# A change to a kernel

A Trainium2 kernel in Tile. Each change is traced through the code before it is run; then its result is given, and at the end why.

## The inputs

From the reference program:

~~~python
D_MODEL = 1024
BATCH = 1
SEQ = 1024
DEPTH = 1
GRID_W = 64
CTX_LEN = 256
HEAD_DIM = 64
N_Q_HEADS = 8
N_KV_HEADS = 2
GROUP = N_Q_HEADS // N_KV_HEADS
WINDOW = 128
BLOCK = 128
ROPE_THETA = 10000.0
N_FOURIER_GROUPS = 4
FOURIER_GROUP_CH = 128
FOURIER_W = N_FOURIER_GROUPS * FOURIER_GROUP_CH
Q_W = N_Q_HEADS * HEAD_DIM
KV_W = N_KV_HEADS * HEAD_DIM
IN_W = Q_W + 2 * KV_W + FOURIER_W + 2 * D_MODEL
D_FF = 2816
CONV_WIDTH = 3
EPS = 1e-6
NEG = -1e30
kernel_name = "hybrid_swa_fnet_convffn_dit_block"
_drawn_inputs = setup_inputs
def setup_inputs(seed: int = 0) -> dict:
    key = jax.random.key(seed)
    ks = jax.random.split(key, 19)
    f32 = jnp.float32
    D = D_MODEL
    def nrm(k, shape, s):
        return jax.random.normal(k, shape, f32) * s
    return {
        'x': nrm(ks[0], (BATCH, SEQ, D), 1.0),
        'c': nrm(ks[1], (BATCH, D), 1.0),
        'ctx': nrm(ks[2], (BATCH, CTX_LEN, D), 1.0),
        'c_ctx': nrm(ks[3], (D,), 1.0),
        'w_mod': nrm(ks[4], (DEPTH, D, 6 * D), 0.5 * D ** -0.5),
        'b_mod': nrm(ks[5], (DEPTH, 6 * D), 0.01),
        'g_pre1': 1.0 + nrm(ks[6], (DEPTH, D), 0.05),
        'g_post1': 1.0 + nrm(ks[7], (DEPTH, D), 0.05),
        'g_pre2': 1.0 + nrm(ks[8], (DEPTH, D), 0.05),
        'g_post2': 1.0 + nrm(ks[9], (DEPTH, D), 0.05),
        'w_in': nrm(ks[10], (DEPTH, D, IN_W), D ** -0.5),
        'sink': nrm(ks[11], (DEPTH, N_Q_HEADS), 0.5),
        'w_pa': nrm(ks[12], (DEPTH, Q_W, D), Q_W ** -0.5),
        'w_pf': nrm(ks[13], (DEPTH, FOURIER_W, D), FOURIER_W ** -0.5),
        'w_out': nrm(ks[14], (DEPTH, D, D), D ** -0.5),
        'w_up': nrm(ks[15], (DEPTH, D, 2 * D_FF), D ** -0.5),
        'conv_w': nrm(ks[16], (DEPTH, CONV_WIDTH, D_FF), CONV_WIDTH ** -0.5),
        'conv_b': nrm(ks[17], (DEPTH, D_FF), 0.01),
        'w_down': nrm(ks[18], (DEPTH, D_FF, D), D_FF ** -0.5),
    }
def setup_inputs(seed=0):
    import zlib
    import numpy as np
    out = dict(_drawn_inputs(seed))
    spreads = {}
    factors = {'b_mod': 3.678,
     'g_pre1': 3.364,
     'g_post1': 3.702,
     'g_pre2': 2.998,
     'g_post2': 3.798,
     'sink': 64.0,
     'conv_b': 28.297}
    for name, (base, spread) in spreads.items():
        noise = np.random.default_rng([zlib.crc32(name.encode()), seed]).standard_normal(out[name].shape)
        drawn = base * np.exp(spread * noise) if base else spread * noise
        out[name] = __import__('jax').numpy.asarray(drawn.astype(out[name].dtype))
    for name, factor in factors.items():
        out[name] = (out[name] * factor).astype(out[name].dtype)
    return out
~~~

## The kernel

This version passes the check below. Parts that the changes do not touch are left out, as marked.

~~~python
import math
from contextlib import ExitStack
import numpy as np
import concourse.bass as bass
import concourse.tile as tile
from concourse import mybir
from concourse._compat import with_exitstack
F = mybir.dt.float32
R = mybir.dt.float32r
AF = mybir.ActivationFunctionType
ALU = mybir.AluOpType
AX = mybir.AxisListType
P = 128
D = 1024
# ... lines 15 to 17 left out
KT = D // P
NH, NKV, HD, GRP = 8, 2, 64, 4
FF = 2816
# ... lines 21 to 30 left out
def block_kernel(ctx: ExitStack, tc: tile.TileContext, t: dict, out: bass.AP, dbg: dict):
    nc = tc.nc
    PSUM = bass.MemoryType.PSUM
    def pool(name, bufs=1, side=None, space=None):
# ... lines 35 to 39 left out
        return tc.alloc_tile_pool(name=name, bufs=bufs, reuse_waits="tile", **kw) if space != bass.MemoryType.DRAM else tc.alloc_tile_pool(name=name, bufs=bufs, space=space)
# ... lines 41 to 45 left out
    def s(name, dtype=F):
        return spool.tile([P, 512], dtype, tag="s", name=name, bufs=40)
    load = nc.sync.dma_start
    store = nc.sync.dma_start
    copy = nc.scalar.copy
    def tt(out, a, b, op, eng=None):
        return (eng or nc.vector).tensor_tensor(out=out, in0=a, in1=b, op=op)
    def add(out, a, b, eng=None):
        return tt(out, a, b, ALU.add, eng)
    def sub(out, a, b, eng=None):
        return tt(out, a, b, ALU.subtract, eng)
    def mul(out, a, b, eng=None):
        return tt(out, a, b, ALU.mult, eng)
    def split(hi, lo, src, lo_eng=None):
        copy(hi, src)
        sub(lo, src, fbits(hi), lo_eng)
    def mm3(ps, a, b, start, stop):
        (ah, al), (bh, bl) = a, b
        nc.tensor.matmul(ps, ah, bh, start=start, stop=False, skip_group_check=True)
        nc.tensor.matmul(ps, ah, bl, start=False, stop=False, skip_group_check=True)
        nc.tensor.matmul(ps, al, bh, start=False, stop=stop, skip_group_check=True)
    ident = const.tile([P, P], F, name="ident")
    load(out=ident, in_=t["ident"])
    ones = const.tile([P, P], F, name="ones")
    nc.vector.memset(ones, 1.0)
    vec = const.tile([P, VROWS], F, name="vec")
    sv = const.tile([P, 16], F, name="sv")
    ax = const.tile([P, 2, KT], F, name="ax")
    sx = const.tile([P, 2, KT], F, name="sx")
    a2 = const.tile([P, KT], F, name="a2")
    s2 = const.tile([P, KT], F, name="s2")
# ... lines 77 to 79 left out
    sga_d, sgf_d = dscr("sga_d", [D, S]), dscr("sgf_d", [D, S])
    mf_d = dscr("mf_d", [D, S])
    x1_d = dscr("x1_d", [S, D])
    gt_d = dscr("gt_d", [2, P, D])
    small = pool("small", 1, side="left")
    def tiny(name, n, bufs=4, dtype=F):
        return small.tile([P, n], dtype, tag=f"ty{n}", name=name, bufs=bufs)
    def rstd_of(parts, name, fill=None):
        v = tiny(f"v{name}", 1, 16)
        add(v, parts[:, 0:1], parts[:, 1:2])
        nc.vector.tensor_scalar(out=v, in0=v, scalar1=1.0 / D, scalar2=EPS, op0=ALU.mult, op1=ALU.add)
# ... lines 91 to 97 left out
        nc.vector.scalar_tensor_tensor(out=n1, in0=r, scalar=v, in1=r, op0=ALU.mult, op1=ALU.mult)
        nc.vector.tensor_scalar(out=n1, in0=n1, scalar1=-0.5, scalar2=1.5, op0=ALU.mult, op1=ALU.add)
        r2 = tiny(f"r2{name}", 1, 16)
        mul(r2, r, n1)
        return r2
    def rstd_steps(parts, name):
        v, sq, r, n1, r2 = (tiny(f"{n}{name}", 1, 16) for n in ("v", "sq", "r", "n1", "r2"))
        def one():
            add(v, parts[:, 0:1], parts[:, 1:2])
            nc.vector.tensor_scalar(out=v, in0=v, scalar1=1.0 / D, scalar2=EPS, op0=ALU.mult, op1=ALU.add)
            nc.scalar.activation(out=sq, in_=v, func=AF.Sqrt)
        def two():
            nc.vector.reciprocal(out=r, in_=sq)
            nc.vector.scalar_tensor_tensor(out=n1, in0=r, scalar=v, in1=r, op0=ALU.mult, op1=ALU.mult)
            nc.vector.tensor_scalar(out=n1, in0=n1, scalar1=-0.5, scalar2=1.5, op0=ALU.mult, op1=ALU.add)
            mul(r2, r, n1)
        return one, two, r2
    def transpose8(xn, psf, name):
        res = []
        for kh in range(2):
            pt = psf(f"pt{name}{kh}")
            for k in range(4):
                nc.tensor.transpose(pt[:, k * P:(k + 1) * P], xn[kh][:, k * P:(k + 1) * P], ident)
            res.append(pt)
        return res
    MOV = {"P1": "B11", "P2": "B21", "P3": "B22", "P4": "T4n", "P5": "T1", "P6": "T2", "P7": "T3"}
    OPS = ("B11", "B21", "T2", "T1", "T3", "T4n", "B22")
    def hb_tiles(hp, ops, n, ta="ha", tb="hb"):
        res = {}
        for o in ops:
            a = [hp.tile([P, 3, 512], R, tag=ta, name=f"{o}a{i}", bufs=n) for i in range(2)]
            b = [hp.tile([P, 1, 512], R, tag=tb, name=f"{o}b{i}", bufs=n) for i in range(2)]
            res[o] = list(zip(a, b))
        return res
    def hb_puts(hb, o, srcs, eng=None):
        for i, ks in ((0, slice(0, 3)), (1, slice(3, 4))):
            for c, src in srcs.items():
                split(*(x[i][:, :, c * P:(c + 1) * P] for x in hb[o]), src.rearrange("p (k n) -> p k n", k=4)[:, ks, :], eng)
    def hb_part(hb, o, cs, k0, k1, eng=None):
        for c, src in cs.items():
            for i, (a, b) in enumerate(((0, 3), (3, 4))):
                a, b = max(a, k0), min(b, k1)
                if a < b:
                    split(*(x[i][:, a - 3 * i:b - 3 * i, c * P:(c + 1) * P] for x in hb[o]),
                          src[:, a * P:b * P].rearrange("p (k n) -> p k n", n=P), eng)
    def moving(hb):
        return {o: [[a[:, 0, :], a[:, 1, :], a[:, 2, :], b[:, 0, :]] for a, b in hb[o]] for o in hb}
    START = [(j, p) for p in ("P1", "P2", "P5", "P6", "P7") for j in range(3)] + [(0, "P4"), (0, "P3")]
    STA = {"P1": "A11", "P2": "A12", "P3": "S4", "P4": "A22", "P5": "S1", "P6": "S2", "P7": "S3"}
    BANK = {"P1": "X", "P6": "X", "P7": "X", "P4": "X", "P5": "Y", "P3": "Y", "P2": "Z"}
    FIRST = {"P1", "P5", "P2"}
    def wino_items(n, start=()):
        items = list(start)
        for i in range(n + 1):
            for p in ("P1", "P2", "P4", "P3", "P6", "P5", "P7"):
                j = i - 1 if p in ("P4", "P3") else i
# ... lines 154 to 161 stand in the diff
            ld, _, nm, _, nk = pairs[j]
            parts = ld[p]
            w = nk * P
            if len(parts) == 1:
                st[j][STA[p]] = s(f"r{p}_{nm}")[:, :w]
                load(out=st[j][STA[p]], in_=parts[0])
                return
            if 2 * w <= 512:
                both = s(f"b{p}_{nm}", R)
                st[j][p] = both[:, :w], both[:, w:2 * w]
            else:
                st[j][p] = s(f"h{p}_{nm}", R)[:, :w], s(f"l{p}_{nm}", R)[:, :w]
            for x, src in zip(st[j][p], parts):
                load(out=fbits(x), in_=src)
        def do_load(j, keys=("A11", "A21", "A12", "A22")):
            ld, _, nm, _, nk = pairs[j]
            for k in keys:
                if k not in st[j]:
                    st[j][k] = s(f"{k}_{nm}")[:, :nk * P]
                    ld(k, st[j][k])
        def do_add(j, o):
            d, nm, w = st[j], pairs[j][2], pairs[j][4] * P
            if o in d:
# ... lines 185 to 200 stand in the diff
            nm, w = pairs[j][2], pairs[j][4] * P
            st[j][p] = (s(f"h{p}_{nm}", R)[:, :w], s(f"l{p}_{nm}", R)[:, :w])
            split(*st[j][p], st[j][STA[p]], eng)
            if not ready(j):
                rest(j)
        def rest(j):
            if "P1" in st[j] and "S3" in st[j]:
                do_add(j, "S2")
                if "P2" in st[j]:
                    do_add(j, "S4")
        def do_mm(j, p, ks=None):
            d, (_, _, nm, hb, nk) = st[j], pairs[j]
            b = BANK[p]
            if p in FIRST and not (ks and ks[0]):
                d[b] = psf(f"{b}_{nm}")
            hi, lo = d[p]
            bh, bl = hb[MOV[p]]
            for k in ks or range(nk):
                mm3(d[b], (hi[:, k * P:(k + 1) * P], lo[:, k * P:(k + 1) * P]), (bh[k], bl[k]),
                    p in FIRST and k == 0, k == nk - 1)
        def do_evac(j, p):
            d, ev, nm = st[j], pairs[j][1], pairs[j][2]
            if p in ("P1", "P6", "P7"):
                d["s" + p] = s(f"sn{p}_{nm}")
                copy(d["s" + p], d["X"])
            q = {"P2": (11, "Z", "sP1"), "P3": (12, "Y", "sP6"), "P4": (21, "X", None), "P7": (22, "Y", "sP7")}.get(p)
            return ev(q[0], d[q[1]], d.get(q[2])) if q else None
        def do_hi(j, p):
            if p in st[j] or ("half", p) in st[j]:
                return
            nm, w = pairs[j][2], pairs[j][4] * P
            st[j]["half", p] = (s(f"h{p}_{nm}", R)[:, :w], s(f"l{p}_{nm}", R)[:, :w])
            copy(st[j]["half", p][0], st[j][STA[p]])
        def do_lo(j, p):
            if p in st[j]:
                return
            st[j][p] = hi, lo = st[j].pop(("half", p))
            sub(lo, st[j][STA[p]], fbits(hi))
# ... lines 239 to 243 left out
        def flush(k):
            fns = due.pop(k, [])
            for fn in fns:
                for n, f in fn() or ():
                    if n:
                        at_item(k + n, f)
                    else:
                        fns.append(f)
        def ahead(k):
            for i in range(k + 1, min(k + 12, m)):
                j, p = items[i]
                if ready(j):
                    if i <= k + (9 if len(pairs[j][0][p]) == 1 else 6) and (j, p) not in seen["l"]:
# ... lines 257 to 261 left out
            for i in range(k + 1, min(k + 6, m)):
                j = items[i][0]
                if not ready(j) and j not in seen["a"]:
                    seen["a"].add(j)
                    do_add(j, "S1")
                    do_add(j, "S3")
                    rest(j)
            for n, fn in ((4, do_lo), (5, do_hi)):
                for i in range(k + 1, min(k + n, m)):
                    if fn is do_lo and ("half", items[i][1]) not in st[items[i][0]] and items[i][1] not in st[items[i][0]]:
                        do_hi(*items[i])
                    fn(*items[i])
        def run2(k0, k1):
            for k in range(k0, k1):
                for h in hooks.get(k, ()):
# ... lines 277 to 279 left out
                j, p = items[k]
                do_mm(j, p)
                d, ev, nm = st[j], pairs[j][1], pairs[j][2]
                if p in ("P1", "P6", "P7"):
                    d["s" + p] = s(f"sn{p}_{nm}")
                    copy(d["s" + p], d["X"])
                    if ready(j):
                        at_item(k + 1, lambda ev=ev, q={"P1": 11, "P6": 12, "P7": 22}[p], x=d["s" + p]: ev(q, None, x))
                q = {"P2": (11, "Z", "sP1"), "P3": (12, "Y", "sP6"), "P4": (21, "X", None), "P7": (22, "Y", "sP7")}.get(p)
# ... lines 289 to 292 left out
        m = len(items)
        def lead(k):
            for ahead, what in ((11, "l"), (5, "a"), (3, "c")):
                if 0 <= k + ahead < m:
                    j, p = items[k + ahead]
# ... lines 298 to 302 left out
                    elif j not in seen[what]:
# ... lines 304 to 306 left out
                        else:
                            do_add(j, "S1")
                            do_add(j, "S3")
                            rest(j)
        def main(k):
            do_mm(*items[k])
            with tc.high_priority(offset=300):
                post[k + 1] = do_evac(*items[k])
            after(k)
        def after(k):
            for fn in later.pop(k, ()):
                fn()
            if post.get(k):
                fn = post.pop(k)()
                if fn:
                    later.setdefault(k + 2, []).append(fn)
        def run(k0, k1):
            for k in range(k0, k1):
                for h in hooks.get(k, ()):
                    h()
                lead(k)
                if k >= 0:
                    main(k)
            if k1 == m:
                after(m)
        def mm(k, ks=None):
            do_mm(*items[k], ks)
        def evac(k, late=False):
            post[k + 1] = do_evac(*items[k])
            if not late:
                after(k)
        def evac2(k):
            do_evac(*items[k])
        if slots:
            return run2, ahead, flush, due, do_load, do_conv, do_add, mm, evac2, st
        return run, lead, main, do_load, do_conv, do_add, mm, evac, after, st
    psA = pool("psA", 1, space=PSUM)
    def ps(name):
        return psA.tile([P, 512], F, tag="ps", name=name, bufs=8)
    for r0 in range(0, VROWS, P):
        nr = min(P, VROWS - r0)
        vt = s(f"vt{r0}")
        load(out=vt[:nr, :P], in_=t["vecs"][r0:r0 + nr, :])
        pv = ps(f"pv{r0}")
        nc.tensor.transpose(pv[:, :nr], vt[:nr, :P], ident[:nr, :nr])
        copy(vec[:, r0:r0 + nr], pv[:, :nr])
    nc.scalar.activation(out=sv, in_=vec[:, VC:VC + 16], func=AF.Sigmoid)
    nc.scalar.activation(out=small.tile([P, 1], F, name="warm"), in_=sv[:, 0:1], func=AF.Sqrt, scale=0.0)
    mul(sv, sv, vec[:, VC:VC + 16])
    hbp = pool("hb1", 1, side="right")
    hb = hb_tiles(hbp, ("B11", "T1"), 4, "ga", "gb")
    misc = pool("miscW", 1, side="left")
    sv32 = misc.tile([P, KT, 32], F, name="sv32")
    nc.vector.memset(sv32, 0.0)
    nc.vector.tensor_copy(sv32[:, :, 0:2], sv.rearrange("p (c k) -> p k c", c=2))
    sel = misc.tile([P, 2], F, name="sel")
    nc.vector.tensor_reduce(out=sel, in_=ident.rearrange("p (g c) -> p c g", g=4)[:, 0:2, :], op=ALU.add, axis=AX.X)
    x_in = t["x"]
    w_mod = t["w_mod"]
    hraw = {}
    def wm_load(k, c0):
        wm = misc.tile([P, 512], F, tag="wm", name=f"wm{c0}_{k}", bufs=6)
        load(out=wm, in_=w_mod[k * P:(k + 1) * P, c0:c0 + 512])
        return wm
    xs, wms = {}, {}
    junk = misc.tile([P, 512], F, tag="junk", name="junk")
    def x_load(tk):
        xs[tk] = [s(f"x{tk}{i}") for i in range(2)]
        for i in range(2):
            load(out=xs[tk][i], in_=x_in[tk * P:(tk + 1) * P, i * 512:(i + 1) * 512])
    def wm_quarter(a, q, k):
        load(out=a.rearrange("p (w c) -> p w c", w=2),
             in_=w_mod[k * P:(k + 1) * P, :2 * D].rearrange("p (w c) -> p w c", w=2)[:, :, q * 256:(q + 1) * 256])
    def wm_stage(q):
        for k in range(KT):
            i = q % 2 * 8 + k
            if i == 15:
                a = misc.tile([P, 512], F, tag="wm", name=f"wm{q}", bufs=6)
            else:
                if i % 3 == 0:
                    st_.append(hbp.tile([P, 3, 512], F, tag="ha", name=f"ws{q}{i}", bufs=10))
                a = st_[-1][:, i % 3, :]
            wms[q, k] = a
            wm_quarter(a, q, k)
    st_ = []
    def x_square(tk):
        if tk % 2 == 0:
            xss[tk] = tiny(f"ss{tk}", 4, 16)
        ss = xss[tk - tk % 2]
        for i in range(2):
            nc.scalar.activation(out=junk, in_=xs[tk][i], func=AF.Square, accum_out=ss[:, tk % 2 * 2 + i:tk % 2 * 2 + i + 1])
    xss, xr_ = {}, {}
    def x_norm(tk, fill=()):
# ... lines 400 to 406 left out
        nc.vector.tensor_scalar(out=v, in0=v, scalar1=1.0 / D, scalar2=EPS, op0=ALU.mult, op1=ALU.add)
# ... lines 408 to 410 left out
        mul(n1, r, r)
        mul(n1, n1, v)
        between()
        nc.vector.tensor_scalar(out=n1, in0=n1, scalar1=-0.5, scalar2=1.5, op0=ALU.mult, op1=ALU.add)
        mul(r, r, n1)
        for t_ in range(2):
            xr_[tk + t_] = r[:, t_:t_ + 1]
        for f in fill:
            f()
    def x_scale(tk, h, eng):
        if eng is None:
            nc.scalar.activation(out=xs[tk][h], in_=xs[tk][h], func=AF.Identity, scale=xr_[tk])
        else:
            eng.tensor_scalar(out=xs[tk][h], in0=xs[tk][h], scalar1=xr_[tk], scalar2=1.0, op0=ALU.mult, op1=ALU.mult)
    def affine(out, src, kh, eng, ks):
        for k in ks:
            a, b = ax[:, 0, kh * 4 + k:kh * 4 + k + 1], sx[:, 0, kh * 4 + k:kh * 4 + k + 1]
            o, i = out[:, k * P:(k + 1) * P], src[:, k * P:(k + 1) * P]
            if eng is None:
                nc.scalar.activation(out=o, in_=i, func=AF.Identity, scale=a, bias=b)
            else:
                eng.tensor_scalar(out=o, in0=i, scalar1=a, scalar2=b, op0=ALU.mult, op1=ALU.add)
    def x_turn(tk):
        pt[tk] = transpose8(xs[tk], ps, f"x{tk}")
    pt = {}
# ... lines 436 to 448 stand in the diff
        for k in ks:
            g = k % 4 * 32
            nc.tensor.matmul(modp[q][g:g + 32, :], sv32[:, k, :], wms[q, k], start=k < 4, stop=k >= 4, skip_group_check=True)
    def mod_copy(q):
        rows = s(f"mc{q}")
        nc.vector.tensor_copy(rows, modp[q])
        modp[q] = rows
    def mod_turn(q):
        pm = ps(f"pm{q}")
        for i in range(4):
            nc.tensor.matmul(pm[:, 2 * i:2 * i + 2], modp[q][:, i * P:(i + 1) * P], sel, start=True, stop=True)
        modp[q] = pm
    def mod_vec(q):
        k0, ks = 2 * q, slice(2 * q, 2 * q + 2)
        for c in range(2):
            add(sx[:, c, ks], modp[q][:, c:4:2], vec[:, VSH1 + k0:VSH1 + k0 + 2])
            add(ax[:, c, ks], modp[q][:, 4 + c:8:2], vec[:, VSC1 + k0:VSC1 + k0 + 2])
            nc.vector.scalar_tensor_tensor(out=ax[:, c, ks], in0=ax[:, c, ks], scalar=1.0, in1=vec[:, VG1 + k0:VG1 + k0 + 2],
                                           op0=ALU.add, op1=ALU.mult)
    w_in = t["w_in"]
    ropet = [[misc.tile([P, 512], F, tag=f"rope{i}{h}", name=f"rope{i}{h}") for h in range(2)] for i in range(2)]
    def rope_load():
        for i in range(2):
            for h in range(2):
                load(out=ropet[i][h], in_=t["rope"][i, :, h * 512:(h + 1) * 512])
    SWAP = [(i + 16) % 32 for i in range(32)]
    def w_quads(w, c1, c2):
        def ld(key, q):
            c, kh = (c1, c2)[int(key[1]) - 1], int(key[2]) - 1
            load(out=q.rearrange("p (k c) -> p k c", k=4),
                 in_=w[kh * 512:(kh + 1) * 512, c:c + P].rearrange("(k p) c -> p k c", p=P))
        return ld
    def raw_evac(post, name):
        def ev(q, pst, sn):
            d = s(f"c{q}_{name}")
            if sn is None:
                copy(d, pst)
# ... lines 486 to 489 left out
    def rope_split(src, h, name, dst, r):
        sh = s(f"sh{name}")
        nc.vector.stream_shuffle(sh, src, SWAP)
        mul(sh, sh, ropet[1][h], nc.gpsimd)
        mul(src, src, ropet[0][h])
        add(src, src, sh, nc.gpsimd)
        def done():
            hi, lo = s(f"rh{name}", R), s(f"rl{name}", R)
            split(hi, lo, src)
            for d, part in zip(dst, (hi, lo)):
                store(out=d[r:r + P, h * 512:(h + 1) * 512], in_=fbits(part))
        return done
# ... lines 502 to 512 left out
            store(out=(sga_d, sgf_d)[m][j * P:(j + 1) * P, h * 512:(h + 1) * 512], in_=d)
        return post
    ft = {}
    def post_f(j):
        def post(m, h, d):
            ft[j + m, h] = d
        return post
    mov = moving(hb)
    def w_in_pair(c1, c2, post, nm):
        return (w_quads(w_in, c1, c2), raw_evac(post, nm), nm, mov, 4)
    def g_pair(j):
        return w_in_pair(GA0 + j * P, GF0 + j * P, post_g(j), f"g{j}")
    pairs = []
    for j in range(6):
        pairs.append(g_pair(j))
        if j == 2:
            pairs.append(w_in_pair(K0, V0, post_kv, "kv"))
        if j in (2, 4):
            pairs.append(w_in_pair(Q0 + (j - 2) * P, Q0 + (j - 1) * P, post_q(j - 2), f"q{j - 2}"))
    pairs += [w_in_pair(F0 + j * P, F0 + (j + 1) * P, post_f(j), f"f{j}") for j in (0, 2)]
    pairs += [g_pair(j) for j in (6, 7)]
    items = wino_items(len(pairs), START)
    hooks = {}
# ... lines 536 to 556 stand in the diff
            else:
                add(a2[:, ks], pc[:, :4], vec[:, VSC2 + h * 4:VSC2 + h * 4 + 4])
# ... lines 559 to 586 stand in the diff
        ss = tiny(f"css{i}", 2, 8)
        for h in range(2):
            load(out=xt[h], in_=t["ctx"][i * P:(i + 1) * P, h * 512:(h + 1) * 512])
            junk = s(f"jc{i}{h}")
            nc.scalar.activation(out=junk, in_=xt[h], func=AF.Square, accum_out=ss[:, h:h + 1])
        r = rstd_of(ss, f"c{i}")
        for h in range(2):
            nc.vector.tensor_scalar_mul(xt[h], xt[h], r)
        cxt[i] = xt
    def ctx_turn(i):
        for kh, pt in enumerate(transpose8(cxt[i], ps, f"c{i}")):
            for k in range(4):
                kk = kh * 4 + k
                if i == 0 and k % 2 == 0:
                    hcr[kk // 2] = s(f"hcr{kk // 2}")
                o = (kk % 2) * L + i * P
                o, a, b = hcr[kk // 2][:, o:o + P], ax[:, 1, kk:kk + 1], sx[:, 1, kk:kk + 1]
                if kh == 0:
                    nc.scalar.activation(out=o, in_=pt[:, k * P:(k + 1) * P], func=AF.Identity, scale=a, bias=b)
                else:
                    nc.vector.tensor_scalar(out=o, in0=pt[:, k * P:(k + 1) * P], scalar1=a, scalar2=b, op0=ALU.mult, op1=ALU.add)
    def ctx_split():
# ... lines 609 to 615 left out
    def fold_group(g):
# ... lines 617 to 622 left out
        sub(tu[:, g:g + 1], pt_[:, o:o + 1], pt_[:, o + 1:o + 2])
        sub(tu2[:, g:g + 1], pt_[:, o + 2:o + 3], pt_[:, o + 3:o + 4])
# ... lines 625 to 627 left out
        sub(fo[:, 1:], f0[:, 1:], f1[:, :0:-1], nc.gpsimd)
# ... lines 629 to 631 left out
        for w, src in enumerate((fe, fo)):
            d = s(f"fd{g}{w}")
            for e, op in enumerate((add, sub) if w == 0 else (sub, add)):
# ... lines 635 to 639 left out
            fold[g].append(d)
    NI = len(items)
    where = {it: k for k, it in enumerate(items)}
    NP = len(pairs)
    for g in range(4):
        at(where[NP - 4 + g // 2, "P3"] + 2 + g % 2, lambda g=g: fold_group(g))
    at(NI - 14, lambda: ctx_norm(0))
    at(NI - 13, lambda: ctx_norm(1))
    at(NI - 10, lambda: ctx_turn(0))
    at(NI - 8, lambda: ctx_turn(1))
    at(NI - 6, ctx_split)
    vT, dtr = [], {}
    def late_loads(i):
        if i == 0:
            c128.append(s("c128"))
            load(out=c128[0][:, :2 * P], in_=t["dftc"])
            alt.append(s("alt"))
            load(out=alt[0], in_=t["alt"].to_broadcast([P, 512]))
        elif i == 1:
            for j in range(4):
                wkv[j] = s(f"wkv{j}")
                load(out=wkv[j].rearrange("p (k c) -> p k c", k=2),
                     in_=w_in[j * 256:(j + 1) * 256, K0:K0 + 256].rearrange("(k p) c -> p k c", p=P))
        elif i == 2:
            for j in range(4):
                wr = wkv[j]
                wkv[j] = (s(f"wkvh{j}", R), s(f"wkvl{j}", R))
                split(*wkv[j], wr)
        elif i == 3:
            for h in range(2):
                vT.append(s(f"vT{h}"))
                load(out=vT[h], in_=v_d[:, h * 512:(h + 1) * 512])
        else:
            for j in range(2):
                dtr[0, j] = s(f"dt0{j}")
                load(out=dtr[0, j], in_=t["dft"][0, j * P:(j + 1) * P, :])
# ... lines 676 to 682 stand in the diff
        wm_stage(0)
        wm_stage(1)
        for j in range(3):
            pre(j, ("A11",))
        wm_stage(2)
        wm_stage(3)
        x_load(4)
        x_load(5)
        pre(0, ("A12",))
        x_load(6)
        x_load(7)
        pre(1, ("A12",))
        pre(2, ("A12",))
        for j in range(3):
            pre(j, ("A21", "A22"))
        rope_load()
        hb.update(hb_tiles(hbp, [o for o in OPS if o not in hb], 10))
        mov.update(moving(hb))
        for tk in range(2):
            x_square(tk)
        x_norm(0)
        for tk in range(2, 4):
            x_square(tk)
        for tk in range(2):
            for i in range(2):
                x_scale(tk, i, nc.vector)
        x_turn(0)
        x_turn(1)
        x_norm(2)
        mod_rows(0, range(4))
        for tk in range(2, 4):
            for i in range(2):
                x_scale(tk, i, nc.vector)
        x_raw(0)
        x_raw(1)
        x_turn(2)
        x_turn(3)
        x_raw(2)
        x_raw(3)
        mod_rows(0, range(4, 8))
# ... lines 723 to 755 stand in the diff
                nc.tensor.transpose(p_[:, k * P:(k + 1) * P], xs[tk][kh][:, k * P:(k + 1) * P], ident)
# ... lines 757 to 854 stand in the diff
            lead(k)
            evac(k)
        for k in range(15, 17):
            lead(k)
            mm(k)
            evac(k)
    run(17, NI - 5)
    with tc.manual_schedule():
        lead(NI - 5)
        lead(NI - 4)
        mm(NI - 5)
        evac(NI - 5)
        for i in range(3, 5):
            late_loads(i)
        late_loads(2)
        mm(NI - 4)
        mm(NI - 3)
        evac(NI - 3)
        pkv = [ps(f"pkv{m}") for m in range(2)]
        for j in range(4):
            wh, wl = wkv[j]
            for k in range(2):
# ... lines 877 to 881 left out
        ptu = ps("ptu")
# ... lines 883 to 886 left out
        misc.release()
        hbp.release()
        mid = pool("mid", 1, side="right")
        miscA = pool("miscA", 1, side="left")
        def m2(name, dtype=F):
            return mid.tile([P, 512], dtype, tag="m", name=name, bufs=28)
        def mp(name, w, dtype=F):
            return mid.tile([P, 640], dtype, tag="p", name=name, bufs=12)[:, :w]
        def m4(name, dtype=F):
            return mid.tile([P, 1024], dtype, tag="l", name=name, bufs=6)
# ... lines 897 to 906 left out
        for kv in range(NKV):
            kt_ = m4(f"kst{kv}", R)
            load(out=fbits(kt_[0:64, :]), in_=kh_d[kv * 64:(kv + 1) * 64, :])
            load(out=fbits(kt_[64:128, :]), in_=kl_d[kv * 64:(kv + 1) * 64, :])
            kst.append(kt_)
        mask = miscA.tile([P, 1152], F, tag="mask", name="mask")
        load(out=mask, in_=t["mask"])
        snk = miscA.tile([P, NH], F, tag="snk", name="snk")
        load(out=snk, in_=t["sink"].to_broadcast([P, NH]))
# ... lines 916 to 919 left out
        copy(vcT[:, :L], pkv[1][:, :L])
# ... lines 921 to 923 left out
        for kv in range(NKV):
            load(out=fbits(kc[0:64, kv * L:(kv + 1) * L]), in_=fbits(kcs[kv * 64:(kv + 1) * 64, :L]))
            load(out=fbits(kc[64:128, kv * L:(kv + 1) * L]), in_=fbits(kcs[kv * 64:(kv + 1) * 64, L:]))
        for j in range(2):
            dtr[1, j] = s(f"dt1{j}")
            load(out=dtr[1, j], in_=t["dft"][1, j * P:(j + 1) * P, :])
        nsnk = miscA.tile([P, NH], F, tag="nsnk", name="nsnk")
        nc.vector.tensor_scalar_mul(nsnk, snk, -1.0)
        after(NI - 2)
        evac(NI - 2)
        after(NI - 1)
        evac(NI - 1)
        after(NI)
        psA.release()
    psB = pool("psB", 1, space=PSUM)
    def ps1(name, tag="ps", bufs=2):
        return psB.tile([P, 512], F, tag=tag, name=name, bufs=bufs)
    vst = {}
    def v_stack(i, src):
        pv = ps1(f"pvs{i}", "pt")
# ... lines 944 to 948 left out
        copy(hi[:, :, 0, :], pvv)
        sub(hi[:, :, 1, :], pvv, fbits(hi[:, :, 0, :]))
# ... lines 951 to 953 left out
    def dft_chan(g):
        chan[g] = []
        for w in range(2):
            pa_ = ps1(f"pab{g}{w}", "pt")
# ... lines 958 to 961 left out
            chan[g].append((hi, lo))
    pqs = {}
    def dft_pos(g, wide=False):
        if wide:
            pp = psB.tile([P, 1024], F, tag="ss", name=f"ppq{g}", bufs=2)
# ... lines 967 to 974 left out
    def dft_out(g):
# ... lines 976 to 978 left out
        for w, e in ((0, 0), (1, 1)):
            cs = slice(e * 256, e * 256 + 256)
            m = 4 + 4 * w + g
            nc.vector.scalar_tensor_tensor(out=tmp[:, cs], in0=alt[:, :256], scalar=tuo[:, m:m + 1], in1=pq[w][:, cs], op0=ALU.mult, op1=ALU.add)
        sub(o0[:, 0::2], tmp[:, :256], pq[1][:, :256])
        sub(o0[:, 1::2], pq[0][:, 256:], tmp[:, 256:])
# ... lines 985 to 1001 left out
    class Unit:
# ... lines 1003 to 1040 left out
        def turn(self, j):
            pp = ps1(f"pp{self.nm}{j}", "pt")
            for g in range(GRP):
                nc.tensor.transpose(pp[:, g * P:(g + 1) * P], self.pt[g][:, j * P:(j + 1) * P], ident)
            self.parts[j] = (m2(f"ph{self.nm}{j}", R), m2(f"pl{self.nm}{j}", R))
            split(*self.parts[j], pp)
# ... lines 1047 to 1054 left out
        def fold(self):
# ... lines 1056 to 1058 left out
            c0 = (self.b % 4) * P
# ... lines 1060 to 1065 left out
        load(out=raw.rearrange("p (k c) -> p k c", k=4), in_=w[:, j * P:(j + 1) * P].rearrange("(k p) c -> p k c", p=P))
        return raw
    def merge_w(w, j, nm, eng=nc.gpsimd, raw=None):
# ... lines 1069 to 1226 left out
    def ps(name):
        return psC.tile([P, 512], F, tag="ps", name=name, bufs=8)
# ... lines 1229 to 1239 left out
        load(out=raw, in_=t["w_out"][k * P:(k + 1) * P, h * 512:(h + 1) * 512])
        if h == 0:
            if k == 0:
                w0 = [hbl.tile([P, 3, 512], R, tag="ha", name=f"w0a{i}", bufs=4)[:, j, :] for i in range(4) for j in range(3)]
                w0s.extend(w0 + [hbl.tile([P, 1, 512], R, tag="hb", name=f"w0b{i}", bufs=4)[:, 0, :] for i in range(4)])
# ... lines 1245 to 1256 left out
    yp, ry, pt = {}, {}, {}
    for h in range(2):
        load(out=G1[h], in_=gt_d[0, :, h * 512:(h + 1) * 512])
    def y_mm(tk, h, ks=range(KT)):
# ... lines 1261 to 1274 left out
    def y_norm(tk, n, fill=()):
# ... lines 1276 to 1303 left out
        eng.tensor_scalar(out=zn[tk, h], in0=xr[tk][h], scalar1=ry[tk, 1], scalar2=1.0, op0=ALU.mult, op1=ALU.mult)
    def y_turn(tk):
        pt[tk] = transpose8([zn[tk, h] for h in range(2)], ps, f"z{tk}")
        for kh in range(2):
            h2[tk, kh] = s(f"h2{tk}{kh}")
    def y_affine(tk, kks, eng):
        for kk in kks:
            kh, c = kk // 4, slice(kk % 4 * P, kk % 4 * P + P)
# ... lines 1312 to 1316 left out
    for tk in range(NT):
# ... lines 1318 to 1325 left out
    CH = [(0, HF % 3)] + [(c, 3) for c in range(HF % 3, HF, 3)]
# ... lines 1327 to 1348 left out
    def up_pair(i, f):
        gt = {}
        def finish():
# ... lines 1352 to 1356 left out
            def conv():
                nc.vector.scalar_tensor_tensor(out=tb, in0=u[:, 0:1024], scalar=cw[0], in1=tb, op0=ALU.mult, op1=ALU.add)
                nc.vector.scalar_tensor_tensor(out=tb, in0=u[:, 2:1026], scalar=cw[2], in1=tb, op0=ALU.mult, op1=ALU.add)
# ... lines 1360 to 1387 left out
    def d_load(c, kh, n):
        k0, nk = CH[c]
# ... lines 1390 to 1396 left out
    def d_place(c, o):
        slot = (c * 7 + OPS.index(o)) % 9
        parts = []
        for i in range(2):
            if slot < 7:
                hp, n = (hbl, 4) if slot < 2 else (hbp, 10)
                a = hp.tile([P, 3, 512], R, tag="ha", name=f"d{o}{c}{i}", bufs=n)
                parts.append([a[:, k, :] for k in range(3)])
            else:
                hp, n = (hbl, 4) if slot == 7 and i == 0 else (hbp, 10)
                parts.append([hp.tile([P, 1, 512], R, tag="hb", name=f"d{o}{c}{i}{k}", bufs=n)[:, 0, :] for k in range(3)])
# ... lines 1408 to 1419 left out
        def diff(d, a, b, k, eng=None):
# ... lines 1421 to 1463 left out
    def down_pair(c, m):
        last = c == len(CH) - 1
        ld = {p: [d[m] for d in g_d[c, p]] for p in STA}
        half = set()
# ... lines 1468 to 1501 left out
    hb = hb_tiles(hbl, ("B11", "B21"), 4)
    mov = moving(hb)
    START = [(j, p) for p, n in (("P1", 3), ("P2", 2), ("P5", 3), ("P6", 3), ("P7", 3)) for j in range(n)] + [(0, "P4"), (0, "P3"), (1, "P4")]
    pairs = [(w_quads(t["w_up"], f * P, FF + f * P), up_pair(i, f), f"u{f}", mov, 4)
# ... lines 1506 to 1510 left out
    items = wino_items(len(pairs), START)
    pos = {it: k for k, it in enumerate(items)}
    hooks = {}
# ... lines 1514 to 1524 left out
    run, ahead, flush, due, pre, conv, sums, mm, evac, st = wino(pairs, items, ps, hooks, True)
    with tc.manual_schedule():
        for tk in range(NT):
# ... lines 1528 to 1565 left out
        hbp = pool("hb2", 1, side="right")
        hb.update(hb_tiles(hbp, OPS[2:], 10))
        mov.update(moving(hb))
        def t1(c, eng=None):
            sub(h2[c, 0], h2[c + 4, 0], h2[c, 0], eng)
        def t2(c, eng=None):
# ... lines 1572 to 1688 left out
def _tables():
    f32 = np.float32
    half = HD // 2
# ... lines 1692 to 1695 left out
    ar, ac = (row[:, None] * inv).astype(f32), (col[:, None] * inv).astype(f32)
# ... lines 1697 to 1709 left out
    pc = 2 * np.pi * ((c[:, None] * c[None, :]) % P) / P
# ... lines 1711 to 1722 left out
def _arrays(a):
# ... lines 1724 to 1728 left out
    rows = np.stack([b[2], a["g_post1"].reshape(D), b[5], a["g_post2"].reshape(D)])
# ... lines 1730 to 1748 left out
~~~

## The check

Each version is built for the chip and then run in the instruction-level simulator with its race detector on. The run must end, and the outputs must be finite and agree with the reference within bounds. A version can fail by a data race, a semaphore race, a deadlock, NaN or inf, wrong values, a read of memory that it has not written, or a refusal by the build. The simulator fills memory that was never written with NaN and refuses most reads of bytes that still belong to an earlier tile. Tile gives a tile its slot at its first write; tiles of one tag take their slots in the order in which the code first writes them, while other ready work may be reordered; a deadlock over slots is found when the kernel is built. The race detector takes semaphore waits and drains, with what follows from them, as order. Queue order serves between TensorE's matmuls and transposes, except in the row-tile case below; on another engine it does not order a compute instruction's write after an earlier compute instruction's read, whatever the distance. It also counts as data races, when nothing orders them, two engines on one PSUM bank and 32-partition quadrant, reads included; two matmuls from different row tiles of one tiling mode into one bank and quadrant; and two Pool instructions in which different Q7 cores both read or both write the same 16 partitions, the cores being counted from each operand's start partition. A wait on an engine's compute instruction covers its earlier compute instructions. Most reads of SBUF or PSUM bytes last written under another tensor's name are refused, padding included.

## Change 1, to the kernel above

~~~diff
--- before.py
+++ after.py
@@ -154,8 +154,9 @@
                 if 0 <= j < n and (j, p) not in items:
                     items.append((j, p))
         return items
-    def wino(pairs, items, psf, hooks, slots=False):
+    def wino(pairs, items, psf, hooks, slots=False, seng=None):
         st = [dict() for _ in pairs]
+        seng = seng or nc.gpsimd
         def ready(j):
             return isinstance(pairs[j][0], dict)
         def do_fetch(j, p):
@@ -185,16 +186,16 @@
                 return
             if o == "S1":
                 d[o] = s(f"{o}_{nm}")[:, :w]
-                add(d[o], d["A21"], d["A22"], nc.gpsimd)
+                add(d[o], d["A21"], d["A22"], seng)
             elif o == "S3":
                 d[o] = d["A21"]
-                sub(d[o], d["A11"], d["A21"], nc.gpsimd)
+                sub(d[o], d["A11"], d["A21"], seng)
             elif o == "S2":
                 d[o] = d["A11"]
-                sub(d[o], d["S1"], d["A11"], nc.gpsimd)
+                sub(d[o], d["S1"], d["A11"], seng)
             else:
                 d[o] = d["A12"]
-                sub(d[o], d["A12"], d["S2"], nc.gpsimd)
+                sub(d[o], d["A12"], d["S2"], seng)
         def do_conv(j, p, eng=None):
             if p in st[j]:
                 return
@@ -436,13 +437,15 @@
     def x_raw(tk):
         hraw[tk, 1] = s(f"hr{tk}1")
         copy(hraw[tk, 1], pt[tk][1])
-    def x_first(tk, ks=range(4), kh=0):
+    def x_first(tk, ks=range(4), kh=0, eng=None):
         if ks[0] == 0:
             hraw[tk, kh] = s(f"hr{tk}{kh}")
-        affine(hraw[tk, kh], pt[tk][kh], kh, nc.vector if (tk + kh) % 2 else None, ks)
+        affine(hraw[tk, kh], pt[tk][kh], kh, eng, ks)
     def x_second(tk, ks, eng):
         affine(hraw[tk, 1], hraw[tk, 1], 1, eng, ks)
     modp = {}
+    sel0 = misc.tile([P, P], F, name="sel0")
+    nc.vector.tensor_scalar_mul(sel0, ones, sel[:, 0:1])
     def mod_rows(q, ks):
         if ks[0] == 0:
             modp[q] = ps(f"mr{q}")
@@ -536,21 +539,21 @@
     def at(k, *fns):
         hooks.setdefault(k, []).extend(fns)
     def gate_rows(i, h):
-        def done(acc):
+        def done(rows):
             pg = ps(f"pg{i}{h}")
-            nc.tensor.matmul(pg, ones, acc, start=True, stop=True)
+            nc.tensor.matmul(pg, sel0, rows, start=True, stop=True)
             bt, gp = s(f"bt{i}{h}"), s(f"gp{i}{h}")
             load(out=bt, in_=t["rows"][2 * i:2 * i + 1, h * 512:(h + 1) * 512].to_broadcast([P, 512]))
             load(out=gp, in_=t["rows"][2 * i + 1:2 * i + 2, h * 512:(h + 1) * 512].to_broadcast([P, 512]))
             add(bt, pg, bt)
-            mul(bt, bt, gp, nc.gpsimd)
+            mul(bt, bt, gp)
             store(out=gt_d[i, :, h * 512:(h + 1) * 512], in_=bt)
         return done
     def col_vec(w, h):
-        def done(acc):
+        def done(rows):
             pc = ps(f"pc{w}{h}")
             for k in range(4):
-                nc.tensor.matmul(pc[:, k:k + 1], acc[:, k * P:(k + 1) * P], ones[:, 0:1], start=True, stop=True)
+                nc.tensor.matmul(pc[:, k:k + 1], rows[:, k * P:(k + 1) * P], sel[:, 0:1], start=True, stop=True)
             ks = slice(h * 4, h * 4 + 4)
             if w == 0:
                 add(s2[:, ks], pc[:, :4], vec[:, VSH2 + h * 4:VSH2 + h * 4 + 4])
@@ -559,28 +562,38 @@
                 nc.vector.scalar_tensor_tensor(out=a2[:, ks], in0=a2[:, ks], scalar=1.0, in1=vec[:, VG2 + h * 4:VG2 + h * 4 + 4],
                                                op0=ALU.add, op1=ALU.mult)
         return done
-    groups = []
-    for h in range(2):
-        for c0, done in ((2 * D, gate_rows(0, h)), (3 * D, col_vec(0, h)), (4 * D, col_vec(1, h)), (5 * D, gate_rows(1, h))):
-            groups.append((c0 + h * 512, done))
-    wmt, accs = {}, {}
-    def adaln_load(i):
-        g, k = divmod(i, KT)
-        wmt[i] = wm_load(k, groups[g][0])
-    def adaln_step(i):
-        g, k = divmod(i, KT)
-        if k == 0:
-            accs[g] = s(f"acc{g}")
-            nc.vector.tensor_scalar_mul(accs[g], wmt[i], sv[:, k:k + 1])
-        else:
-            nc.vector.scalar_tensor_tensor(out=accs[g], in0=wmt[i], scalar=sv[:, k:k + 1], in1=accs[g], op0=ALU.mult, op1=ALU.add)
-    def a0(i):
-        return 17 + i * 7 // 8
-    for i in range(8 * KT):
-        at(a0(i), lambda i=i: adaln_load(i))
-        at(a0(i) + 4, lambda i=i: adaln_step(i))
-        if i % KT == KT - 1:
-            at(a0(i) + 7, lambda g=i // KT: groups[g][1](accs[g]))
+    groups = [((c0 * 2 + h) * 512, done) for c0, f in ((2, lambda h: gate_rows(0, h)), (3, lambda h: col_vec(0, h)),
+                                                       (4, lambda h: col_vec(1, h)), (5, lambda h: gate_rows(1, h)))
+              for h, done in ((h, f(h)) for h in range(2))]
+    wmt, rowp = {}, {}
+    def ada_load(g, ks, spare=True):
+        for k in ks:
+            if k < 6 and spare:
+                if k % 3 == 0:
+                    st_.append(hbp.tile([P, 3, 512], F, tag="ha", name=f"wa{g}{k}", bufs=10))
+                wmt[g, k] = st_[-1][:, k % 3, :]
+                load(out=wmt[g, k], in_=w_mod[k * P:(k + 1) * P, groups[g][0]:groups[g][0] + 512])
+            else:
+                wmt[g, k] = wm_load(k, groups[g][0])
+    def ada_rows(g, half):
+        if half == 0:
+            rowp[g] = ps(f"ar{g}")
+        for k in range(half * 4, half * 4 + 4):
+            o = k % 4 * 32
+            nc.tensor.matmul(rowp[g][o:o + 32, :], sv32[:, k, :], wmt[g, k], start=k < 4, stop=k >= 4, skip_group_check=True)
+    def ada_copy(g):
+        rows = s(f"ac{g}")
+        copy(rows, rowp[g])
+        rowp[g] = rows
+    def ada_done(g):
+        groups[g][1](rowp[g])
+    for g in (6, 7):
+        k0 = 20 + (g - 6) * 10
+        for k in range(KT):
+            at(k0 + k, lambda g=g, k=k: ada_load(g, (k,), False))
+        at(k0 + 8, lambda g=g: ada_rows(g, 0))
+        at(k0 + 12, lambda g=g: (ada_rows(g, 1), ada_copy(g)))
+        at(k0 + 15, lambda g=g: ada_done(g))
     hcr, hc, cxt, wkv = {}, {}, {}, {}
     def ctx_norm(i):
         xt = [s(f"cx{i}{h}") for h in range(2)]
@@ -676,7 +689,7 @@
     c128, alt = [], []
     for i, k in enumerate((14, 11)):
         at(NI - k, lambda i=i: late_loads(i))
-    run, lead, main, pre, conv, sums, mm, evac, after, st = wino(pairs, items, ps, hooks)
+    run, lead, main, pre, conv, sums, mm, evac, after, st = wino(pairs, items, ps, hooks, seng=nc.vector)
     with tc.manual_schedule():
         for tk in range(4):
             x_load(tk)
@@ -723,33 +736,46 @@
         mod_copy(0)
         mod_turn(0)
         mod_vec(0)
-        for c in (0, 1, 2, 3):
-            x_first(c, (0, 1))
+        def alt_(i):
+            return nc.vector if i % 2 else None
+        for g in range(3):
+            ada_load(g, range(KT))
+        for c in range(4):
+            x_first(c, (0, 1), 0, alt_(c))
         hb_part(hb, "B11", {c: hraw[c, 0] for c in (0, 2, 1, 3)}, 0, 2)
         mod_rows(1, range(8))
+        conv(0, "P1")
+        mm(0, range(2))
         mod_copy(1)
+        conv(1, "P1")
         mod_turn(1)
         mod_vec(1)
         for tk in range(4):
-            x_first(tk, (2, 3))
-        conv(0, "P1")
-        mm(0, range(2))
-        conv(1, "P1")
+            x_first(tk, (2, 3), 0, alt_(tk))
+        mm(1, range(2))
+        conv(2, "P1")
         hb_part(hb, "B11", {c: hraw[c, 0] for c in (0, 2, 1, 3)}, 2, 4)
-        conv(2, "P1")
-        mm(1, range(2))
         mm(2, range(2))
+        mod_rows(2, range(8))
         mm(0, range(2, 4))
-        mod_rows(2, range(8))
         mod_copy(2)
+        mod_turn(2)
         mm(1, range(2, 4))
-        mod_turn(2)
         mod_vec(2)
+        engs = (nc.vector, None, None, nc.vector)
+        b21 = {c: hraw[c, 1] for c in (0, 1, 3, 2)}
+        for c in range(4):
+            x_second(c, (0, 1), engs[c])
         mod_rows(3, range(4))
         mm(2, range(2, 4))
         mod_rows(3, range(4, 8))
+        hb_part(hb, "B21", b21, 0, 2)
+        conv(0, "P2")
         mod_copy(3)
         mod_turn(3)
+        x_square(4)
+        x_square(5)
+        mod_vec(3)
         def turn(tk, kh):
             p_ = ps(f"ptx{tk}{kh}")
             for k in range(4):
@@ -757,98 +783,107 @@
             pt.setdefault(tk, {})[kh] = p_
         def t1(c, eng=None):
             sub(hraw[c, 0], hraw[c + 4, 0], hraw[c, 0], eng)
-        engs = (nc.vector, None, nc.gpsimd, nc.vector)
-        b21 = {c: hraw[c, 1] for c in (0, 3, 1, 2)}
-        for c in range(4):
-            x_second(c, (0, 1), engs[c])
-        mod_vec(3)
-        hb_part(hb, "B21", b21, 0, 2, nc.gpsimd)
         for c in range(4):
             x_second(c, (2, 3), engs[c])
-        x_square(4)
-        x_square(5)
-        conv(0, "P2")
+        hb_part(hb, "B21", b21, 2, 4)
+        mm(3)
         x_norm(4)
         for tk in (4, 5):
             x_scale(tk, 0, nc.vector)
-        mm(3, range(2))
+        conv(1, "P2")
+        x_square(6)
+        x_square(7)
         for tk in (4, 5):
             turn(tk, 0)
-        x_square(6)
-        conv(1, "P2")
-        x_square(7)
+        conv(2, "P2")
+        mm(4)
         x_norm(6)
         for tk in (6, 7):
             x_scale(tk, 0, nc.vector)
-        hb_part(hb, "B21", b21, 2, 4)
-        for tk in (4, 5):
-            x_scale(tk, 1, nc.gpsimd)
-        conv(2, "P2")
-        mm(4, range(2))
-        for tk in (4, 5):
-            x_first(tk, range(4))
-        mm(3, range(2, 4))
+        ada_rows(0, 0)
         for tk in (6, 7):
             turn(tk, 0)
-        mm(4, range(2, 4))
-        t1(0, nc.gpsimd)
-        t1(1, nc.gpsimd)
+        mm(5)
+        ada_rows(0, 1)
+        for tk in range(4, 8):
+            x_first(tk, range(4), 0, alt_(tk // 2 + 1))
+        for c in range(4):
+            t1(c)
         sums(0, "S1")
-        for tk in (6, 7):
-            x_first(tk, range(4))
-        mm(5)
+        hb_puts(hb, "T1", {c: hraw[c, 0] for c in range(4)})
+        conv(0, "P5")
+        ada_copy(0)
+        ada_load(3, range(KT))
+        for tk in range(4, 8):
+            x_scale(tk, 1, None)
+        ada_rows(1, 0)
         for tk in (4, 5):
             turn(tk, 1)
+        ada_rows(1, 1)
+        ada_done(0)
         for tk in (6, 7):
-            x_scale(tk, 1, nc.gpsimd)
-        hb_puts(hb, "T1", {c: hraw[c, 0] for c in range(2)})
-        t1(2)
-        t1(3)
-        conv(0, "P5")
-        hb_puts(hb, "T1", {c: hraw[c, 0] for c in range(2, 4)})
+            turn(tk, 1)
+        mm(6)
         for j in range(1, 3):
             sums(j, "S1")
+            conv(j, "P5")
+        ada_copy(1)
+        ada_load(4, range(KT))
         for j in range(3):
             evac(j)
         for j in range(3, 6):
             evac(j, True)
-        for tk in (4, 5):
+        for tk in range(4, 8):
             x_first(tk, range(4), 1)
-        conv(1, "P5")
-        mm(6)
-        for tk in (6, 7):
-            turn(tk, 1)
-        conv(2, "P5")
-        for j in range(7, 9):
-            mm(j)
-        for tk in (6, 7):
-            x_first(tk, range(4), 1)
+        mm(7)
+        ada_rows(2, 0)
         for j in range(3):
             sums(j, "S3")
             sums(j, "S2")
+        conv(0, "P6")
+        mm(8)
+        ada_rows(2, 1)
+        ada_done(1)
         for c in range(4):
             sub(hraw[c, 0], hraw[c + 4, 1], hraw[c, 0])
-        for j in range(3):
-            conv(j, "P6")
         hb_puts(hb, "T2", {c: hraw[c, 0] for c in range(4)})
-        for j in range(9, 12):
-            mm(j)
-        for c in range(4):
-            sub(hraw[c + 4, 0], hraw[c + 4, 1], hraw[c + 4, 0], nc.gpsimd)
+        ada_copy(2)
+        ada_load(5, range(KT))
+        ada_rows(3, 0)
+        ada_rows(3, 1)
+        ada_done(2)
+        ada_copy(3)
+        conv(1, "P6")
+        conv(2, "P6")
+        mm(9)
+        ada_rows(4, 0)
+        ada_done(3)
         for j in range(4, 7):
             after(j)
         evac(9)
+        for c in range(4):
+            sub(hraw[c + 4, 0], hraw[c + 4, 1], hraw[c + 4, 0])
+        mm(10)
+        ada_rows(4, 1)
+        ada_copy(4)
         hb_puts(hb, "T3", {c: hraw[c + 4, 0] for c in range(4)})
+        mm(11)
+        ada_rows(5, 0)
+        ada_done(4)
         for j in range(3):
             conv(j, "P7")
         evac(10)
         evac(11)
         for c in range(4):
-            sub(hraw[c, 0], hraw[c, 1], hraw[c, 0], nc.gpsimd)
+            sub(hraw[c, 0], hraw[c, 1], hraw[c, 0])
         for k in range(-12, 12):
             lead(k)
-        for j in range(12, 15):
-            mm(j)
+        mm(12)
+        ada_rows(5, 1)
+        ada_copy(5)
+        mm(13)
+        mm(14)
+        ada_done(5)
         hb_puts(hb, "T4n", {c: hraw[c, 0] for c in range(4)})
         hb_puts(hb, "B22", {c: hraw[c + 4, 1] for c in range(4)})
         for k in range(12, 15):
~~~

### Trace

1. The diff, hunk by hunk.
 - `wino` gains `seng`, default `nc.gpsimd`; S1 to S4 use it.
 - `x_first` takes `eng`. New `sel0` is a [128,128] F tile in `misc`, built from `ones` and `sel`.
 - `gate_rows` and `col_vec` now receive a row tile and use `sel0` or `sel[:, 0:1]`.
 - `adaln_*` becomes `ada_load/rows/copy/done`: tags `ha` (10), `wm` (6), `s` (40), `ps` (8 banks).
 - Groups are reordered; groups 6 and 7 go through hooks from item 20.
 - The first `wino` call gets `seng=nc.vector`.
 - The body of the first `manual_schedule` is reordered, with `ada_*` for groups 0 to 5 woven in.

2. Is the new arithmetic right? `sel` sums `ident` over g at column g*32+c, so `sel[p,0]` is 1 where p%32 = 0. `sv32[:, k, 0]` is the first conditioning vector, so row 32g of `rowp` holds its products for k = g and g+4. `matmul(pg, sel0, rows)` adds rows 0, 32, 64 and 96 into every partition. `col_vec` does the same with `rows` stationary. `(c0 * 2 + h) * 512` gives 2048 and 2560 for c0 = 2, matching `2 * D + h * 512`. The values are right.

3. Accumulation in `ada_rows`: k = 0..3 have `start=True` at partitions 0, 32, 64, 96, and k = 4..7 add. The Trainium skill's PSUM page says a first matmul clears the bank only on the quadrants written, so the four groups stay independent. These are column tiles, each with all 128 rows; closed.

4. Operands. `sel0` is written by VectorE after `ones` and `sel`, in `misc`, before any use. `mul(bt, bt, gp)` moves to VectorE with both inputs in SBUF. `copy(rows, rowp[g])` is ScalarE reading PSUM. `x_second` and the subtractions only leave Pool. All legal.

5. Tag `ha`, 10 slots. `wm_stage` writes 5 tiles per pair of quarters, 10 in all. The next first writes are wa0, wa1, wa2 (2 each), B21 (2), wa3, wa4, T2, wa5, T3, T4n, B22. wa0 takes the two tiles that `mod_rows(0)` frees. wa1's first tile needs the tile shared by quarters 0 and 1, freed by `mod_rows(1)`, later in code. Does that cycle? `mod_rows(1)` needs only loads issued earlier, and no later load on the sync queue is needed before `mod_rows(3)`. With each engine in its own code order this resolves. Live tiles at T4n and B22: B21, T2, T3, T4n, B22 = 10. Fits.

6. Tag `wm`, 6 slots: quarters 1 and 3 hold two, wa0 and wa1 four, and wa2's two wait for `mod_rows(1)` and `mod_rows(3)`. No cycle. For group 6, loads at items 20..27 meet `ada_rows(6, 0)` at 28, so the seventh load waits two items. `run(17, NI - 5)` is outside `manual_schedule`, so other ready loads can pass it. Closed.

7. Tag `ps`, 8 banks, in the first block. After `mod_vec(3)` the banks X0, X1, X2 are open: P1 opens X, and P6, P7, P4 still add into it. `mm(3)` opens Z0 (4). `turn(4,0)`, `turn(5,0)`: 6. `mm(4)`: Z1, 7. `ada_rows(0, 0)`: ar0, 8. `turn(6,0)` is a ninth. Does it hang? `x_first(4)` and `x_first(5)` use `alt_(tk // 2 + 1)` = `alt_(3)`, VectorE. They read banks 4 and 5, and nothing ahead of them on VectorE needs `turn(6,0)`. They free two banks; `turn(6,0)` and `turn(7,0)` proceed. ScalarE's `x_first(6)` then frees one for `mm(5)` (Z2). Only a wait.

8. The next stretch. `ada_copy(0)` frees ar0, leaving X0..X2 and Z0..Z2 = 6. Then:
   `ada_rows(1, 0)` takes ar1: 7.
   `turn(4, 1)`: 8.
   `turn(5, 1)`: a ninth.
 Who can free a bank?
 - ar1: `ada_copy(1)`, which reads what `ada_rows(1, 1)` writes. That is behind `turn(5, 1)` on TensorE.
 - bank of `turn(4, 1)`: `x_first(tk, range(4), 1)`, after all evacs in code.
 - Z0..Z2: `evac(3..5, True)`, whose `q` is `(11, "Z", "sP1")`. That needs sP1 from `evac(0..2)`, which is `copy(d["s" + p], d["X"])` on ScalarE, behind `ada_copy(1)` on ScalarE.
 - X0..X2: only at P4, much later.

9. Could VectorE break the loop? After `ada_rows(1, 1)` comes `ada_done(0)`, whose `add(bt, pg, bt)` on VectorE reads `pg`. `pg` is a further bank, written on TensorE behind `turn(5, 1)`. So VectorE stops there too, before the sums for pairs 1 and 2 and before any evac. `conv(1, "P5")` also waits for its sum, ahead of the ScalarE copies. Even with one bank found, `pg`, `turn(6, 1)`, `turn(7, 1)` and `mm(6)`'s Y0 ask for four more before the first evac in code.

10. Does the older order show that this limit binds? There, after `mm(5)`: 6 open, `turn(4,1)` and `turn(5,1)` make exactly 8, then `evac(3..5)` frees the Z banks before `mm(6)`. Later, X and Y make 6 and `turn(6,1)`, `turn(7,1)` make 8. It stays within 8 in code order; the new order peaks at 13.

11. Would reordering rescue it? If `ada_rows(1, 1)` could go ahead of `turn(5, 1)`, ar1 would be copied and freed, and the evacs could follow. The block stands under `with tc.manual_schedule():`, whose name and hand-interleaved content point to code order on each engine. Its body is not printed, so this remains the one doubt.

12. Remaining places. For `s`, live tiles near `x_first(4..7, 1)` are 12 A, 3 S1, 12 `hraw`, 4 P5 halves, ac1, 3 evacuated tiles and 4 new: 39 of 40, with bt and gp leaving by their store. Tight, not shown to lock. `sel0` adds 512 bytes per partition, small.

13. Forecast: the values, operand rules and the `ha` and `wm` rotations hold. The fault met first is the PSUM slot cycle of steps 8 and 9: `turn(5, 1)` waits for a bank, and every release of one stands behind it on TensorE, ScalarE or VectorE. The build should report a deadlock, unless the manual block allows TensorE to reorder.

Verdict before the run: it deadlocks (chance of passing: 20 in 100).

### Result

The version deadlocked.

~~~text
DeadlockException: Deadlock detected!
Tile ptx51_799 (needed by I-800, InstMatmult from kernel.py::782) is waiting for a slot of tag 'ps' of pool 'psA' (bufs=8); all of that tag's slots are held by X_g0_439, X_g1_471, X_g2_498, Z_g0_616, Z_g1_666, Z_g2_708, ar1_789, ptx41_794.
If the tiles on a line above must be live at the same time, raise bufs= for their tag or give some of them another tag.
  line 1780, in kernel: with tile.TileContext(nc, schedule_with_timeline_sim=True) as tc:
~~~

## Trying a fix

Steps 8 and 9 found it: `ptx51_799` is the ninth tile; three `X`, three `Z`, `ar1_789` and `ptx41_794` hold all 8 banks. The six evacs must precede this stretch, and the patch puts them after `x_first(4..7)`: ahead of all four calls, VectorE would wait on `mm(5)`, itself needing banks those calls free.

~~~diff
--- before.py
+++ after.py
@@ -815,4 +815,8 @@
         ada_copy(0)
         ada_load(3, range(KT))
+        for j in range(3):
+            evac(j)
+        for j in range(3, 6):
+            evac(j, True)
         for tk in range(4, 8):
             x_scale(tk, 1, None)
@@ -830,8 +834,4 @@
         ada_copy(1)
         ada_load(4, range(KT))
-        for j in range(3):
-            evac(j)
-        for j in range(3, 6):
-            evac(j, True)
         for tk in range(4, 8):
             x_first(tk, range(4), 1)
~~~

The `Z` banks leave before `ada_rows(1, 0)`. Three `X`, `ar1`, two turns, `pg` and `turn(6, 1)` make eight; `pg` then leaves for `turn(7, 1)`, and `ar1` for Y0. In tag `s` the earlier evacs reach about 38 of 40, and `ac1` about 39, so slots there stay tight. Later stretches peak at eight banks with releases ahead in engine order. A fault in the unseen hooks or left-out lines remains possible, but a pass is likelier. Chance of passing: 77 in 100.

The patched version passed the check.

The run confirms that the moved evacs end the bank cycle; the patched version was not run on a chip. The patch cures the fault and keeps the whole change; the half-one `x_scale` calls now queue behind the evacs' copies on ScalarE. "must precede this stretch" is false: with `ada_rows(1, 1)` and `ada_copy(1)` ahead of the turns, evacs between `turn(5, 1)` and `ada_done(0)` would also serve. That `evac(3..5)` ends the `Z` banks rests on left-out lines of `raw_evac`; the pass bears it out.

## Why change 1 failed

The rule, from the message: a tile whose tag has no free slot waits, and the build stops when no holder can be released. Before the change, `adaln_step` gathered these products on VectorE in an `s` tile. They held no PSUM bank until the closing matmul, so the transposes and the open X and Z banks fitted by themselves.

On a chip. The build stops while the instructions are being ordered, so no program exists and nothing reaches a chip.

The trace in hindsight. The forecast was right. Step 8 decided it: its ninth bank and its eight holders are those of the message. Step 10 is false in one number: "the new order peaks at 13". `ada_done(0)` ends `pg` with `add(bt, pg, bt)` before the last two turns, so at `mm(6)` code order holds X 3, Z 3, `ar1`, four transposes and Y0, 12 in all; still above 8.

Step 11 rested on the unprinted body of `manual_schedule`; the result settles that no reordering freed a bank. Its sentence that `ada_rows(1, 1)` ahead of `turn(5, 1)` would let `ar1` be copied and freed is false while the other engines keep code order: on ScalarE `ada_copy(1)` stands behind `conv(1, "P5")`, whose sum on VectorE stands behind `add(bt, pg, bt)`, and `pg` is written behind `turn(5, 1)`.

Step 7's ninth bank was only a wait, as the message stops later. Step 12's count of 39 rests partly on left-out evacuation lines; the patched version's pass shows that tag `s` does not lock there, not that the count is exact.

To carry over. When new tiles are woven into a hand-ordered block, count the open tiles of their tag at each first write; where every slot is held, check that some holder's last use does not stand behind that write on its own engine or through another.
